# A change to a kernel

A Trainium2 kernel in raw Bass. Each change is traced through the code before it is run; then its result is given, and at the end why.

## The inputs

From the reference program:

~~~python
D_MODEL = 1024
BATCH = 1
SEQ = 256
DEPTH = 2
HEAD_DIM = 64
MIX_WIDTH = D_MODEL
MOBA_HEADS = 6
MLSTM_HEADS = 4
SWA_Q_HEADS = 6
SWA_KV_HEADS = 2
MOBA_WIDTH = MOBA_HEADS * HEAD_DIM
MLSTM_WIDTH = MLSTM_HEADS * HEAD_DIM
SWA_Q_WIDTH = SWA_Q_HEADS * HEAD_DIM
SWA_KV_WIDTH = SWA_KV_HEADS * HEAD_DIM
MOBA_BLOCK = 256
MOBA_TOPK = 3
MOBA_Q_CHUNK = 64
MLSTM_CHUNK = 64
CONV_WIDTH = 4
SWA_WINDOW = 128
ROPE_THETA = 10000.0
D_FF = 4 * D_MODEL
NORM_EPS = 1e-6
IN_SPLITS = (MOBA_WIDTH, MOBA_WIDTH, MOBA_WIDTH, SWA_Q_WIDTH, SWA_KV_WIDTH, SWA_KV_WIDTH, 2 * MLSTM_WIDTH, MLSTM_WIDTH, MLSTM_WIDTH, MLSTM_HEADS, MLSTM_HEADS)
IN_WIDTH = sum(IN_SPLITS)
GRID_W = 64
CTX_LEN = 256
N_Q_HEADS = 8
N_KV_HEADS = 2
GQA_GROUP = N_Q_HEADS // N_KV_HEADS
ATTN_WIDTH = N_Q_HEADS * HEAD_DIM
KV_WIDTH = N_KV_HEADS * HEAD_DIM
CONV_GROUPS = 4
CONV_WIDTH_2 = CONV_GROUPS * 64
CONV_K = 3
FOURIER_GROUPS = 4
FOURIER_GROUP_DIM = 64
N_BRANCHES = 3
D_FF_2 = 4 * D_MODEL
Q_BLOCK = 128
def setup_inputs(seed=0):
    out = dict(first_inputs(seed))
    for name, value in second_inputs(seed + 1).items():
        if name != "x":
            out[name + "_2"] = value
    return out
def setup_inputs(seed=0):
    import zlib
    import numpy as np
    out = dict(_drawn_inputs(seed))
    spreads = {}
    factors = {'conv_b': 4.109,
     'igate_b': 41.654,
     'mlstm_norm': 4.577,
     'moba_q_norm': 8.0,
     'moba_k_norm': 8.0,
     'swa_q_norm': 8.0,
     'swa_k_norm': 8.0,
     'swa_sinks': 3.645,
     'ctx_2': 8.0,
     'c_ctx_2': 3.045,
     'b_mod_2': 4.688,
     'g_norm1_2': 4.441,
     'g_norm2_2': 3.526,
     'g_q_2': 8.0,
     'g_k_2': 8.0}
    for name, (base, spread) in spreads.items():
        noise = np.random.default_rng([zlib.crc32(name.encode()), seed]).standard_normal(out[name].shape)
        drawn = base * np.exp(spread * noise) if base else spread * noise
        out[name] = __import__('jax').numpy.asarray(drawn.astype(out[name].dtype))
    for name, factor in factors.items():
        out[name] = (out[name] * factor).astype(out[name].dtype)
    return out
~~~

## The kernel

This version passes the check below. Parts that the changes do not touch are left out, as marked.

~~~python
from contextlib import ExitStack
import numpy as np
import concourse.bass as bass
from concourse import mybir
F32 = mybir.dt.float32
F32R = mybir.dt.float32r
ALU = mybir.AluOpType
ACT = mybir.ActivationFunctionType
AX_X = mybir.AxisListType.X
P = 128
D = 1024
KT = D // P
S = 256
NT = S // P
DEPTH = 2
# ... lines 16 to 53 left out
class Layer:
    def __init__(self, l):
# ... lines 56 to 60 left out
        self.m_mlp = Slot(self.c_o + 4, True)
        self.c_mlp = self.m_mlp.next
        self.end = self.c_mlp + 32
LAYERS = []
for _l in range(DEPTH):
    LAYERS.append(Layer(_l))
class Pass:
    def __init__(self, p):
        self.p, self.layer, self.stream = p, (0, 0, 1)[p], (1, 0, 0)[p]
# ... lines 70 to 77 left out
        self.m_mlp = Slot(self.c_o + 4, not mini)
        self.c_mlp = self.m_mlp.next
        self.end = self.c_mlp + 32
        self.g = GR1 * DEPTH + GR2 * p + mini
        self.u = UC1 * DEPTH + UC2 * p
        self.t = 12 * DEPTH + 14 * p + 4 * mini
        self.src = 3 * DEPTH + 4 * p + mini
        self.norm = 2 * DEPTH + 2 * p + mini
        self.pow = 5 * DEPTH + 3 * p + 2 * mini
        self.mlp = DEPTH + p
# ... lines 88 to 94 left out
assert Slot.made == DEPTH * 6
NO_SLOT = Slot(0, False)
class Early:
    def __init__(self, q, mini):
        self.q, self.stream = q, 1 if mini else q.stream
        self.src, self.t, self.norm, self.pow = ((q.src - 1, q.t - 4, q.norm - 1, q.pow - 2) if mini else
                                                 (q.src, q.t, q.norm, q.pow))
EARLY = {DEPTH - 1: Early(PASSES[0], False), PASSES[0].mlp: Early(PASSES[1], False), PASSES[1].mlp: Early(PASSES[2], True)}
NARROW = [k.c_in for k in LAYERS]
K_ID, K_ONE, K_TRI = 0, 128, 256
# ... lines 105 to 110 left out
def shape_constants():
# ... lines 112 to 116 left out
    low = np.float32(-1e30)
    causal = np.where(i[None, :] > i[:, None], low, 0)
    window = np.where(i[None, :] <= i[:, None], low, 0)
# ... lines 120 to 145 left out
def build(nc, a, out):
    with ExitStack() as ctx:
        at = [16512]
        def sb(name, shape, dt=F32, where=None):
            size = 4 * int(np.prod(shape[1:]))
            offset = at[0] if where is None else where
            if where is None:
                at[0] += (size + 31) // 32 * 32
            return nc.alloc_sbuf_tensor_at(name, shape, dt, offset=offset)
# ... lines 155 to 163 left out
        at_yn = at[0]
# ... lines 165 to 168 left out
        GN = sb("GN", [P, DEPTH, 4, DH])
# ... lines 170 to 174 left out
        CT = sb("CT", [P, K_W])
        PAR = sb("PAR", [P, 256])
        MOD = sb("MOD", [P, DEPTH, 48, 2])
        MN = sb("MN", [P, DEPTH, ML_H * DH])
        IFB = sb("IFB", [P, DEPTH, 2 * ML_H])
        SK = sb("SK", [P, DEPTH, SWA_H])
        NSK = sb("NSK", [P, DEPTH, SWA_H])
        GQ2 = sb("GQ2", [P, DEPTH, 2, DH])
# ... lines 183 to 203 left out
        SCL = sb("SCL", [P, DEPTH, 2, KT, 2])
# ... lines 205 to 214 left out
        PTM = sb("PTM", [P, 3, ML_H, P])
        V65 = sb("V65", [P, NT, ML_H, DH + 1], F32, at_ah)
        PR0 = sb("PR0", [P, P], F32, at_z)
        PR1 = sb("PR1", [P, P], F32, at_z + 512)
        ROWS = sb("ROWS", [P, 2, 512], F32, at_yn)
        TMP = sb("TMP", [P, 2, 512], F32, at_pm)
        U2 = sb("U2", [P, 2, 512], F32, at_pm)
        RL = sb("RL", [P, 2, 512], F32, at_pt)
        DG = sb("DG", [P, NT, ML_H, P], F32, at_ptm)
        SG = sb("SG", [P, 4, S], F32, at_ptm)
        SO = sb("SO", [P, NT, ML_H * DH], F32, at_ptm)
        HIDH = sb("HIDH", [P, 2, 4, S], F32R, at_z)
        HIDL = sb("HIDL", [P, 2, 4, S], F32R, at_z + 8192)
        GA = sb("GA", [P, NT, 3 * D], F32, at_z)
        ZN = sb("ZN", [P, NT, 1024], F32, at_z + 24576)
        M2 = sb("M2", [P, NT, D], F32, at_z + 24576)
        A12 = sb("A12", [P, 2, 2, S], F32, at_yn)
        YA = sb("YA", [P, NT, 512], F32, at_yn + 4096)
        UB = sb("UB", [P, 3, 2, S], F32, at_pm)
        TM = sb("TM", [P, 2, 512], F32, at_pt)
        DGB = sb("DGB", [P, 8, P], F32, at_pt)
        at_end = at[0]
        at[0] = at_scratch
        CTX = sb("CTX", [P, NT, D])
        QK2 = sb("QK2", [P, NT, 12, DH])
        at_qt2 = at[0]
        QT2 = sb("QT2", [P, 4, S])
        KTB = sb("KTB", [P, 2, 2 * S])
        VB = sb("VB", [P, 2 * NT, P])
        GTB = sb("GTB", [P, D], F32, at_qt2)
        CXP = sb("CXP", [P, 2, S + 2])
        YC = sb("YC", [P, 2, S])
        YF = sb("YF", [P, 2, S])
        at[0] = max(at_end, at[0])
        assert at[0] <= nc.sbuf_usable_end, at[0]
        IDM = CT[:, K_ID:K_ID + P]
        ONES = CT[:, K_ONE:K_ONE + P]
        TRI = CT[:, K_TRI:K_TRI + P]
        PS = ctx.enter_context(nc.psum_tensor("PS", [P, 8, 512], F32))
        s_cst = sem("constants_loaded")
        s_row = sem("parameter_rows_loaded")
        s_xin = sem("x_loaded")
# ... lines 257 to 346 left out
        s_gt = sem("gate_rows")
# ... lines 348 to 365 left out
        def chunks1(l):
# ... lines 367 to 378 left out
            yield from mod_chunks(LAYERS[l].m_mlp)
# ... lines 380 to 382 left out
        def chunks2(q):
# ... lines 384 to 400 left out
            yield from mod_chunks(q.m_mlp)
# ... lines 402 to 406 left out
        def scaled_by(e):
            return norm_scale(e.q, 0, e.stream)
        def norm_scale(q, n, stream):
            return (lambda k: SCL[:, q.layer, n, k, stream:stream + 1],
                    lambda k: MOD[:, q.layer, M_SH[n] + k, stream:stream + 1])
# ... lines 412 to 416 left out
        def _(sp):
# ... lines 418 to 438 left out
            for l in range(DEPTH):
# ... lines 440 to 454 left out
        def _(pool):
# ... lines 456 to 461 left out
            for l in range(DEPTH):
                for j, width in enumerate((2, 24, 2 * (NQK - 12), 8, 2)):
                    rsqrt(5 * l + j, width)
            pool.wait_ge(s_src, 3 * DEPTH - 1)
# ... lines 466 to 474 left out
        def _(act):
# ... lines 476 to 497 left out
            def parameters():
                act.wait_ge(s_par, 1)
                cast(PAR[:, 0:120], PS[:, 6, 0:120])
                cast(PAR[:, 128:236], PS[:, 7, 0:108]).then_inc(s_parc, 1)
                act.wait_ge(s_parc, 1)
            def silu_c():
                nc.scalar.activation(SGC[:, :], PAR[:, 64:80], ACT.Sigmoid).then_inc(s_cs, 1)
# ... lines 505 to 514 left out
            def sum_squares(src, free=None, m=NO_SLOT):
                for half in range(2):
                    if half:
                        spare(m, 0)
# ... lines 519 to 525 left out
            def high(n, scale=None, shift=None, steps=range(4)):
                for s in steps:
                    act.wait_ge(s_tp, n + s - steps[0] + 1)
# ... lines 529 to 543 left out
                        cast(dst, TMP[:, s % 2, :]).then_inc(s_thi, 1)
            def copy_group(pair, c, dst, n):
                act.wait_ge(s_used, c + 1 + HL_N)
                for t in range(NT):
                    last = cast(dst[:, t, :], PS[:, 2 * pair + t, 0:n])
                last.then_inc(s_gfree, 1)
            def spare(m, j):
                if m.here:
                    ahead(m.c + j)
            def rows_out(m, banks):
                if m.here:
                    for j in range(2):
                        act.wait_ge(s_used, m.c + 2 * j + 2 + HL_N)
                        cast(ROWS[0:4, j, :], PS[0:4, banks[j], :]).then_inc(s_mrow, 1)
                    ahead(m.c + 2)
                    ahead(m.c + 3)
            def mlp(q, c, u):
                e = EARLY.get(q)
# ... lines 562 to 567 stand in the diff
                            sum_squares(CTX if e.stream else X)
                        if e and i == 3 and j == 5:
                            act.wait_ge(s_hl, 16 * q + 16)
                            act.wait_ge(s_scl, 2 * e.q.layer + 1)
                            high(e.t, *scaled_by(e), steps=(0, 1))
                        if e and i == 3 and j > 5:
                            high(e.t + j - 4, *scaled_by(e), steps=(j - 4,))
                        if j < 4:
                            act.wait_ge(s_used, c + 8 * i + j + 1 + HL_N)
                            nc.scalar.activation(RL[:, j % 2, :], PS[:, 4 + (u + j) % 2, :], ACT.Relu).then_inc(s_rl, 1)
                            act.wait_ge(s_rl, 16 * q + 4 * i + j + 1)
                            nc.scalar.activation(HIDH[:, j // 2, 2 * (j % 2):2 * (j % 2) + 2, :].rearrange("p a n -> p (a n)"),
                                                 RL[:, j % 2, :], ACT.Square).then_inc(s_hh, 1)
            for l in range(DEPTH):
                L = LAYERS[l]
                c0, g0, u0, t0, h0 = L.c_in, GR1 * l, UC1 * l, 3 * l, 12 * l
                if l == 0:
                    act.wait_ge(s_xin, 16)
# ... lines 586 to 591 left out
                spare(L.m_in, 1)
                high(4 * t0, lambda k: PAR[:, 8 * l + k:8 * l + k + 1])
# ... lines 594 to 598 left out
                for k in range(12):
# ... lines 600 to 630 left out
                    if k == 11:
                        copy_group(1, c0 + k, Z[:, :, Z_LV:Z_GATE], 512)
                        act.wait_ge(s_gfree, g0 + 8)
                        cast(V65[:, :, :, DH:DH + 1], ONES[:, 0:NT * ML_H].rearrange("p (t h d) -> p t h d", t=NT, d=1))
# ... lines 635 to 683 left out
                spare(L.m_o, 0)
                spare(L.m_o, 1)
                high(4 * t0 + 4)
# ... lines 687 to 689 left out
                sum_squares(X, g0 + 8 + 2, L.m_mlp)
                spare(L.m_mlp, 1)
                high(4 * t0 + 8, lambda k: PAR[:, 16 + 8 * l + k:17 + 8 * l + k])
                rows_out(L.m_mlp, (0, 2))
# ... lines 694 to 698 left out
            def gate_rows(n, banks):
                act.wait_ge(s_gt, n + 1)
                cast(GTB[:, 0:512], PS[:, banks[0], :])
                cast(GTB[:, 512:1024], PS[:, banks[1], :]).then_inc(s_gtc, 1)
            for q in PASSES:
                c0, g0, R = q.c_in, q.g, CTX if q.stream else X
                if q.mini:
# ... lines 706 to 712 left out
                    spare(q.m_in, 0)
                if q.p == 0:
                    spare(q.m_in, 0)
                spare(q.m_in, 1)
                if q.mini:
                    high(q.t, *norm_scale(q, 0, q.stream))
# ... lines 719 to 724 left out
                for k in range(19):
# ... lines 726 to 743 left out
                    if k == 6:
# ... lines 745 to 748 left out
                        cast(VB[:, 2 * q.stream:2 * q.stream + 2, :], ZN[:, :, N_V:1024])
# ... lines 750 to 762 left out
                    if k == 10:
# ... lines 764 to 770 left out
                        keys_out(q.qk, qt0 + 2, q.stream)
                    for v in units(k):
                        if v < 16:
                            h, t = divmod(v, 2)
                            n = 256 if q.stream else 512
                            act.wait_ge(s_n2, q.att + v + 1)
                            act.wait_ge(s_t2, q.att + v + 1)
                            nc.scalar.activation(PM[:, v % 2, 0:n], PS[:, 4 + v % 2, 0:n], ACT.Exp,
                                                 bias=NM2[:, h, t:t + 1], accum_out=SM2[:, h, t:t + 1]).then_inc(s_e2, 1)
                        if v >= 4:
                            h, t = divmod(v - 4, 2)
                            act.wait_ge(s_o2, q.att + v - 4 + 1 + 2)
                            cast(YA[:, t, DH * h:DH * h + DH], PS[:, 2 + v % 2, 0:DH]).then_inc(s_oe2, 1)
                for k in range(19, 23):
                    ahead(c0 + k)
                    if k == 19:
                        high(q.t + 4, steps=(2, 3))
                spare(q.m_o, 0)
                spare(q.m_o, 1)
                high(q.t + 6)
                gate_rows(2 * q.p, (2, 3))
                rows_out(q.m_o, (4, 5))
                for k in range(4):
                    ahead(q.c_o + k)
                sum_squares(R, g0 + 17 + 2, q.m_mlp)
# ... lines 796 to 802 stand in the diff
                act.wait_ge(s_gfree, LP.g + GR2 - 1 + half + 2)
                cols = slice(512 * half, 512 * half + 512)
                act.dma_start(out[0].rearrange("(t p) d -> p t d", p=P)[:, :, cols], X[:, :, cols]).then_inc(s_out, 16)
            act.wait_ge(s_out, 32)
        @block.vector
        def _(dve):
            chain = [0]
            def link(ins):
                chain[0] += 1
                ins.then_inc(s_dv, 1)
                dve.wait_ge(s_dv, chain[0])
            tt, ts, stt = nc.vector.tensor_tensor, nc.vector.tensor_scalar, nc.vector.scalar_tensor_tensor
            for s, n in ((s_lo, RAW_N), (s_used, HL_N), (s_gfree, 2), (s_ufree, 2), (s_tlo, 2), (s_qtc, 2), (s_sm, 2), (s_pt, 2), (s_pe, 2), (s_o, 2), (s_oe, 2),
                         (s_qc2, 2), (s_e2, 2), (s_t2, 2), (s_p2, 2), (s_o2, 2), (s_oe2, 2)):
                dve.sem_inc(s, n)
            def split(c):
                dve.wait_ge(s_hi, c + 1)
                n = chunk_words(c)
# ... lines 821 to 825 left out
            def norm(n, m, src):
                dve.wait_ge(s_ss, n + 1)
                stt(MS[:, 0:2], SSQ[:, 0, :], EPS, SSQ[:, 1, :], ALU.add, ALU.add).then_inc(s_ms, 1)
# ... lines 829 to 832 left out
            def low(n, scale=None, shift=None, steps=range(4)):
                for s in steps:
                    d = 2 * s
                    hi = AH[:, d:d + 2, :].rearrange("p a n -> p (a n)").bitcast(F32)
                    lo = AL[:, d:d + 2, :].rearrange("p a n -> p (a n)")
                    dve.wait_ge(s_thi, n + s - steps[0] + 1)
                    full = PS[:, 6 + s % 2, :] if scale is None else TMP[:, s % 2, :]
                    if scale is not None and shift is not None and vector_scales(s, shift):
                        for j in range(2):
                            last = ts(TMP[:, s % 2, 256 * j:256 * j + 256], PS[:, 6 + s % 2, 256 * j:256 * j + 256],
                                      scale(d + j), shift(d + j), ALU.mult, ALU.add)
                        link(last)
                    if scale is not None and shift is None:
                        for j in range(2):
                            last = stt(lo[:, 256 * j:256 * j + 256], PS[:, 6 + s % 2, 256 * j:256 * j + 256],
                                       scale(d + j), hi[:, 256 * j:256 * j + 256], ALU.mult, ALU.subtract)
                        last.then_inc(s_tlo, 1)
                    else:
                        tt(lo, full, hi, ALU.subtract).then_inc(s_tlo, 1)
# ... lines 852 to 864 left out
            def spare(m, *js):
                if m.here:
                    for j in js:
                        ahead(m.c + j)
            def mod_out(m, banks):
                if m.here:
                    for j in range(2):
# ... lines 872 to 874 left out
                        tt(MOD[:, l, k:k + 4, :], PS[:, banks[j], 0:8].rearrange("p (c s) -> p c s", s=2),
                           PAR[:, 128 + 48 * l + k:132 + 48 * l + k].unsqueeze(2).to_broadcast((P, 4, 2)),
                           ALU.add).then_inc(s_modc, 1)
            def norm_scales(l, n):
                dve.wait_ge(s_modc, 12 * l + 4 + 6 * n)
                g = PAR[:, 32 + 16 * n + 8 * l:40 + 16 * n + 8 * l].unsqueeze(2).to_broadcast((P, KT, 2))
                last = stt(SCL[:, l, n, :, :], MOD[:, l, M_SC[n]:M_SC[n] + 8, :], 1.0, g, ALU.add, ALU.mult)
# ... lines 882 to 885 left out
            def mlp(q, c, u, m):
                e = EARLY.get(q)
                for i in range(4):
                    for j in range(8):
                        ahead(c + 8 * i + j)
                        if e and i == 2 and j == 4:
                            if e.stream:
                                norm_scales(e.q.layer, 0)
                            norm(e.norm, e.pow, CTX if e.stream else X)
                        if e and i == 3 and j == 5:
                            low(e.t, *scaled_by(e), steps=(0, 1))
                        if e and i == 3 and j > 5:
                            low(e.t + j - 4, *scaled_by(e), steps=(j - 4,))
                        if j < 4:
# ... lines 900 to 902 left out
                            stt(U2[:, j % 2, :], PS[:, 4 + (u + j) % 2, :], 0.0, RL[:, j % 2, :], ALU.max,
# ... lines 904 to 912 left out
            low(0, lambda k: PAR[:, k:k + 1])
# ... lines 914 to 918 left out
            tt(CS[:, :, :].rearrange("p s k -> p (s k)"), PAR[:, 64:80], SGC[:, :], ALU.mult).then_inc(s_cs, 1)
# ... lines 920 to 922 left out
            for l in range(DEPTH):
                L = LAYERS[l]
                c0, g0, u0, t0, h0 = L.c_in, GR1 * l, UC1 * l, 3 * l, 12 * l
                if l:
                    spare(L.m_in, 0)
                    norm(2 * l, 5 * l, X)
                    spare(L.m_in, 1)
                    low(4 * t0, lambda k: PAR[:, 8 * l + k:8 * l + k + 1])
                    spare(L.m_in, 2, 3)
# ... lines 932 to 941 left out
                def qk_norm(r):
                    q, z, n, gains = parts(r)
                    dve.wait_ge(s_rs, 5 * l + 2 + r)
                    rs = RS[:, 0:2 * n].rearrange("p (t h) -> p t h", t=NT).unsqueeze(3)
                    link(tt(q, z, rs.to_broadcast((P, NT, n, DH)), ALU.mult))
                    for i, (h1, h2) in enumerate(gains):
                        qh = QK[:, :, h1:h2, :]
                        g = GN[:, l:l + 1, 2 * r + i:2 * r + i + 1, :].to_broadcast((P, NT, h2 - h1, DH))
                        last = tt(qh, qh, g, ALU.mult)
                    link(last)
                def qk_sin(r):
                    q, z, n, _ = parts(r)
                    sin = CT[:, K_R1 + 64:K_R1 + 128].rearrange("p (t h d) -> p t h d", t=NT, h=1)
                    b = sin.to_broadcast((P, NT, n, 32))
                    tt(z[:, :, :, 0:32], q[:, :, :, 32:64], b, ALU.mult)
                    link(tt(z[:, :, :, 32:64], q[:, :, :, 0:32], b, ALU.mult))
                def qk_cos(r):
# ... lines 959 to 961 left out
                    link(tt(q2, q2, cos.to_broadcast((P, NT, 2 * n, 32)), ALU.mult))
                    tt(q[:, :, :, 0:32], q[:, :, :, 0:32], z[:, :, :, 0:32], ALU.subtract)
                    tt(q[:, :, :, 32:64], q[:, :, :, 32:64], z[:, :, :, 32:64], ALU.add).then_inc(s_qk, 1)
                def convolve(*js):
                    wc = lambda j, q: PAR[:, 80 + 16 * l + 4 * j + q:81 + 16 * l + 4 * j + q]
                    for j in js:
                        for q in range(4):
                            if j == 0:
                                last = ts(CV[:, q, :], XP[:, q, 0:S], wc(0, q), PAR[:, 112 + 4 * l + q:113 + 4 * l + q],
                                          ALU.mult, ALU.add)
                            else:
                                last = stt(CV[:, q, :], XP[:, q, j:j + S], wc(j, q), CV[:, q, :], ALU.mult, ALU.add)
# ... lines 974 to 977 left out
                for k in range(12):
                    if k < 12 - len(late):
                        ahead(c0 + k)
                    if k == 1:
                        dve.wait_ge(s_gfree, g0 + 3)
                        link(tt(G8[:, :, :], Z[:, :, Z_GATE:ZW], IFB[:, l:l + 1, :].to_broadcast((P, NT, 8)), ALU.add))
                        stt(GT1[:, :, :], f, -1.0, f, ALU.mult, ALU.min).then_inc(s_ga, 1)
                        mod_out(L.m_in, (2, 3))
                    if k == 2:
                        dve.wait_ge(s_gl, l + 1)
                        stt(GT2[:, :, :], f, 0.0, GT1[:, :, :], ALU.min, ALU.subtract).then_inc(s_lf, 1)
                    if k == 3:
# ... lines 990 to 992 left out
                        for t in range(NT):
                            last = tt(DG[:, t, :, :], IDM.unsqueeze(1).to_broadcast((P, ML_H, P)),
                                      ES[:, t, :].unsqueeze(2).to_broadcast((P, ML_H, P)), ALU.mult)
# ... lines 996 to 1000 left out
                    if k == 5:
                        dve.wait_ge(s_eb, l + 1)
                        for j in range(3):
                            m = (zero_m if j == 1 else caus).unsqueeze(1).to_broadcast((P, ML_H, P))
# ... lines 1005 to 1008 left out
                    if k == 6:
                        link(tt(RMX[:, 1, :], RMX[:, 1, :], RMX[:, 2, :], ALU.max))
                        link(ts(RR[:, :, :], RMX[:, 0:2, :], 0.0, None, ALU.max))
                        for j in range(3):
                            last = tt(ME[:, j, :, :], ME[:, j, :, :],
                                      RR[:, (j + 1) // 2, :].unsqueeze(2).to_broadcast((P, ML_H, P)), ALU.subtract)
# ... lines 1015 to 1032 left out
                for j in range(3):
                    for b in range(2):
                        m = ME[:, j, b:ML_H:2, :]
                        col = 256 * (j % 2)
                        last = stt(m, PS[:, 4 * (j // 2) + b, col:col + 256].rearrange("p (h n) -> p h n", h=2), ISC, m,
                                   ALU.mult, ALU.mult)
                last.then_inc(s_mp, 1)
                def divide(col, h1):
                    link(nc.vector.reciprocal(RIN[:, h1:h1 + 6, :], SUM[:, h1:h1 + 6, :]))
                    y = YN[:, :, col:col + 6 * DH].rearrange("p t (h d) -> p t h d", h=6)
                    return tt(y, y, RIN[:, h1:h1 + 6, :].rearrange("p h t -> p t h").unsqueeze(3)
                              .to_broadcast((P, NT, 6, DH)), ALU.mult)
                hm = HM[:, :, :].rearrange("p t (h d) -> p t h d", h=ML_H)
                for h in range(13):
# ... lines 1047 to 1073 left out
                    if h == 7:
# ... lines 1075 to 1078 left out
                        link(stt(GT1[:, :, :], DEN[:, :, :], -1.0, DEN[:, :, :], ALU.mult, ALU.max))
                        link(tt(DEN[:, :, :], GT1[:, :, :], GT2[:, :, :], ALU.max))
                        link(nc.vector.reciprocal(DEN[:, :, :], DEN[:, :, :]))
                        link(tt(hm, o[:, :, :, 0:DH], DEN[:, :, :].unsqueeze(3).to_broadcast((P, NT, ML_H, DH)),
# ... lines 1083 to 1091 left out
                    if h == 10:
                        dve.wait_ge(s_rs, 5 * l + 4)
                        link(tt(hm, hm, RS[:, 0:8].rearrange("p (t h) -> p t h", t=NT).unsqueeze(3)
                                .to_broadcast((P, NT, ML_H, DH)), ALU.mult))
                        tt(YN[:, :, MOBA_H * DH:(MOBA_H + ML_H) * DH], HM[:, :, :],
                           MN[:, l:l + 1, :].to_broadcast((P, NT, ML_H * DH)), ALU.mult)
                    if h == 11:
                        dve.wait_ge(s_oe, h0 + 6 + 2)
                        divide(0, 0)
                    if h == 12:
                        tt(SKE[:, :, :], NB[:, 6:12, :], SK[:, l, :].unsqueeze(2).to_broadcast((P, 6, 2)),
                           ALU.add).then_inc(s_ske, 1)
                dve.wait_ge(s_e, h0 + 12)
                dve.wait_ge(s_sko, l + 1)
                link(tt(SUM[:, 6:12, :], SUM[:, 6:12, :], SKE[:, :, :], ALU.add))
                dve.wait_ge(s_oe, h0 + 12 + 2)
                divide(DH * (MOBA_H + ML_H), 6).then_inc(s_src, 1)
                spare(L.m_o, 0, 1)
                low(4 * t0 + 4)
                spare(L.m_o, 2, 3)
                for k in range(4):
                    ahead(L.c_o + k)
                    if k == 0:
                        mod_out(L.m_o, (4, 5))
                    if k % 2:
# ... lines 1117 to 1124 stand in the diff
                    add_group(L.c_mlp + 30 + half, half)
            norm_scales(0, 1)
            dve.wait_ge(s_pad, 1)
            def head_squares(q, n, h1):
                dve.wait_ge(s_sq2, n + 1)
                w = NT * (10 - h1)
                link(nc.vector.tensor_reduce(MS[:, 0:w].rearrange("p (t h) -> p t h", t=NT), QK2[:, :, h1:10, :],
                                             AX_X, ALU.add))
                ts(MS[:, 0:w], MS[:, 0:w], 1.0 / DH, EPS, ALU.mult, ALU.add).then_inc(s_ms, 1)
            def head_norm(q, m, h1, signal):
                dve.wait_ge(s_rs, m + 1)
                w = NT * (10 - h1)
                z = ZN[:, :, N_Q + DH * h1:N_V].rearrange("p t (h d) -> p t h d", d=DH)
                rs = RS[:, 0:w].rearrange("p (t h) -> p t h", t=NT).unsqueeze(3)
                link(tt(QK2[:, :, h1:10, :], z, rs.to_broadcast((P, NT, 10 - h1, DH)), ALU.mult))
                for i, (a1, a2) in enumerate(((h1, 8), (8, 10))):
                    if a1 < a2:
                        h = QK2[:, :, a1:a2, :]
                        last = tt(h, h, GQ2[:, q.layer:q.layer + 1, i:i + 1, :].to_broadcast((P, NT, a2 - a1, DH)),
                                  ALU.mult)
                last.then_inc(s_qk2, 1) if signal else link(last)
            def gate_diagonals(q, n, factor):
                gt = MOD[:, q.layer, M_GT[n]:M_GT[n] + 8, q.stream]
                last = stt(DGB[:, :, :], gt.unsqueeze(2).to_broadcast((P, 8, P)), factor,
                           IDM.unsqueeze(1).to_broadcast((P, 8, P)), ALU.mult, ALU.mult)
                last.then_inc(s_dgb, 1)
            for q in PASSES:
                c0, g0, R = q.c_in, q.g, CTX if q.stream else X
                if q.mini:
                    ahead(q.c - 1)
                    norm(q.norm, q.pow - 1, R)
                    spare(q.m_in, 0)
                    head_squares(q, q.qk - 1, 8)
                    head_norm(q, q.pow, 8, True)
                    spare(q.m_in, 1)
                    low(q.t, *norm_scale(q, 0, q.stream))
                    spare(q.m_in, 2, 3)
                else:
                    spare(q.m_in, 0, 1, 2, 3)
                for k in range(19):
                    ahead(c0 + k)
                    if k == 0:
                        mod_out(q.m_in, q.mod_banks)
                        if q.mini:
# ... lines 1169 to 1173 left out
                    if k == 3:
                        dve.wait_ge(s_ufree, q.u + 3 + 2)
                        link(tt(CXP[:, :, 1:1 + S], UB[:, 1, :, :], UB[:, 2, :, :], ALU.mult))
                        wc = lambda j, b: PAR[:, 224 + 6 * q.layer + 2 * j + b:225 + 6 * q.layer + 2 * j + b]
# ... lines 1178 to 1180 left out
                    if k in (4, 5):
                        for b in range(2):
                            last = stt(YC[:, b, :], CXP[:, b, k - 3:k - 3 + S], wc(k - 3, b), YC[:, b, :], ALU.mult,
# ... lines 1184 to 1187 left out
                    if k == 7:
                        head_squares(q, q.qk, 0)
                        head_norm(q, q.pow + 1, 0, q.stream == 1)
                    if k == 8 and q.stream == 0:
# ... lines 1192 to 1195 left out
                        b = sin.to_broadcast((P, NT, 10, 32))
# ... lines 1197 to 1199 left out
                        link(tt(q2, q2, cos.to_broadcast((P, NT, 20, 32)), ALU.mult))
                        tt(qk[:, :, :, 0:32], qk[:, :, :, 0:32], z[:, :, :, 0:32], ALU.subtract)
                        tt(qk[:, :, :, 32:64], qk[:, :, :, 32:64], z[:, :, :, 32:64], ALU.add).then_inc(s_qk2, 1)
                    for v in units(k):
                        n = 256 if q.stream else 512
# ... lines 1205 to 1215 left out
                for t in range(NT):
                    y = YA[:, t, :].rearrange("p (h d) -> p h d", h=QH)
                    last = tt(y, y, RN2[:, :, t].unsqueeze(2).to_broadcast((P, QH, DH)), ALU.mult)
                last.then_inc(s_src, 1)
                for k in range(19, 23):
                    b, halfs = ((0, (0, 1)), (1, (0, 1)), (2, (0,)), (2, (1,)))[k - 19]
                    ahead(c0 + k)
                    for half in halfs:
# ... lines 1224 to 1228 left out
                        for t in range(NT):
                            ga = GA[:, t, D * b + 512 * half:D * b + 512 * half + 512]
                            dst = M2[:, t, cols] if b == 0 else TM[:, t, :]
                            last = stt(dst, ga, 1.0, PS[:, 2 * half + t, :], ALU.add, ALU.mult)
# ... lines 1233 to 1236 left out
                                last = tt(M2[:, t, cols], M2[:, t, cols], TM[:, t, :], ALU.add)
                            if b == 2 and half == 1:
                                last.then_inc(s_src, 1)
                            else:
                                link(last)
                    if k == 19:
                        low(q.t + 4, steps=(2, 3))
                dve.wait_ge(s_src, q.src + 3)
                gate_diagonals(q, 0, 0.5)
                spare(q.m_o, 0, 1)
                low(q.t + 6)
                spare(q.m_o, 2, 3)
                dve.wait_ge(s_gtc, 2 * q.p + 1)
                for k in range(4):
                    ahead(q.c_o + k)
                    if k == 0:
                        mod_out(q.m_o, (4, 5))
                    if k % 2:
# ... lines 1255 to 1265 stand in the diff
                    add_group(q.c_mlp + 30 + half, half, R, GTB, g0 + 17 + half)
        @block.tensor
        def _(pe):
            mm = nc.tensor.matmul
            pe.wait_ge(s_cst, 16 * N_CONST)
            nc.tensor.transpose(PS[:, 6, 0:120], PR0[0:120, :], IDM[0:120, 0:120])
            nc.tensor.transpose(PS[:, 7, 0:108], PR1[0:108, :], IDM[0:108, 0:108]).then_inc(s_par, 1)
            pe.wait_ge(s_parc, 1)
            def transposes(source, n, src, steps=range(4), m=NO_SLOT, banks=(4, 5), first=0, free=0):
                if m.here:
                    for j in range(3):
                        if free and j != 1:
                            pe.wait_ge(s_gfree, free - (j == 0))
                        mod_chunk(m, j, banks)
                pe.wait_ge(s_src, source + 1)
                for s in range(len(steps)):
                    if m.here and s == 2:
                        mod_chunk(m, 3, banks)
# ... lines 1284 to 1300 left out
            def tokens_out(c, k, bank, kt, n, ah, al, first, last, ts=None, tile=0):
                arrived(c)
                hi, lo = slot(k, kt, n)
                for t in range(NT):
                    o = PS[:, bank + t, 0:n]
                    for j in range(kt):
# ... lines 1307 to 1309 left out
                        mm(o, th, hi[:, j, :], start=first and j == 0, stop=False)
                        mm(o, th, lo[:, j, :], start=False, stop=False)
                        ins = mm(o, tl, hi[:, j, :], start=False, stop=last and j == kt - 1)
                ins.then_inc(s_used, 1)
            def features_out(c, k, bank, ah, al, ts=None):
                arrived(c)
                hi, lo = slot(k, KT, 256)
                for q in range(2):
                    o = PS[:, bank, 256 * q:256 * q + 256]
                    for j in range(KT):
# ... lines 1320 to 1322 left out
                        mm(o, wh, ah[:, j, :], start=j == 0, stop=False)
                        mm(o, wh, al[:, j, :], start=False, stop=False)
                        ins = mm(o, wl, ah[:, j, :], start=False, stop=j == KT - 1)
# ... lines 1326 to 1333 left out
            def mod_chunk(m, j, banks):
                arrived(m.c + j)
                hi, lo = slot(m.c + j, 4, 512)
                for k in range(4):
                    w, o = C4[:, 4 * (j % 2) + k, :], PS[0:4, banks[j // 2], :]
                    mm(o, w, hi[:, k, :], start=j % 2 == 0 and k == 0, stop=False)
                    last = mm(o, w, lo[:, k, :], start=False, stop=j % 2 == 1 and k == 3)
                last.then_inc(s_used, 1)
            def mod_columns(m, banks):
                if m.here:
                    for j in range(2):
                        pe.wait_ge(s_mrow, m.g + j + 1)
                        for k in range(4):
                            last = mm(PS[:, banks[j], 2 * k:2 * k + 2], ROWS[0:4, j, 128 * k:128 * k + 128], SEL[:, :],
                                      start=True, stop=True)
                        last.then_inc(s_mcol, 1)
            def mod_done(m):
                if m.here:
                    pe.wait_ge(s_modc, m.g + 2)
            def mlp(q, c, u, m, ts):
                e = EARLY.get(q)
                for i in range(4):
                    for j in range(4):
                        pe.wait_ge(s_ufree, u + 4 * i + j + 1)
                        features_out(c + 8 * i + j, c + 8 * i + j, 4 + (u + j) % 2, AH, AL,
                                     ts if i == 0 and j == 0 else None)
                        if i == 0 and j == 0:
# ... lines 1361 to 1366 stand in the diff
                        b = j // 2
                        pe.wait_ge(s_hl, 16 * q + 4 * i + 2 * b + 2)
                        tokens_out(c + 8 * i + 4 + j, c + 8 * i + 4 + j, 2 * (j % 2), 4, 512, HIDH[:, b, :, :],
                                   HIDL[:, b, :, :], i == 0 and b == 0, i == 3 and b == 1)
                        if e and i == 3 and j < 3:
                            transposes(e.src, e.t + j + (j > 0), YN, ((0, 1), (2,), (3,))[j], first=j + (j > 0))
            for l in range(DEPTH):
                L = LAYERS[l]
                c0, g0, u0, t0, h0 = L.c_in, GR1 * l, UC1 * l, 3 * l, 12 * l
                pe.wait_ge(s_ufree, u0 + 2)
                pe.wait_ge(s_gfree, g0 + 2)
                ts = transposes(t0, 4 * t0, YN, m=L.m_in, banks=(2, 3))
                tokens_out(c0, 0, 0, KT, 8, AH, AL, True, True, ts)
                for j in range(2):
                    pe.wait_ge(s_ufree, u0 + j + 1)
                    features_out(c0 + 1 + j, 1 + j, 4 + j, AH, AL)
                    if j == 0:
                        mod_columns(L.m_in, (2, 3))
                mod_done(L.m_in)
                for k in range(3, 12):
# ... lines 1387 to 1392 left out
                    if k == 3:
                        pe.wait_ge(s_lf, l + 1)
                        mm(PS[:, 6, 0:4], TRI, GT2[:, 0, :], start=True, stop=True)
                        mm(PS[:, 6, 4:8], ONES, GT2[:, 0, :], start=True, stop=False)
                        mm(PS[:, 6, 4:8], TRI, GT2[:, 1, :], start=False, stop=True).then_inc(s_b, 1)
                    if k == 4:
                        pe.wait_ge(s_dg, l + 1)
                        for t in range(NT):
                            last = mm(PS[:, 6 + t, :], ONES, DG[:, t, :, :].rearrange("p h n -> p (h n)"), start=True,
# ... lines 1402 to 1406 left out
                for j, (t, s) in enumerate(((0, 0), (1, 0), (1, 1))):
                    for h in range(ML_H):
                        r = 64 * (h % 2)
                        col = 256 * (j % 2) + 128 * (h // 2)
                        last = mm(PS[:, 4 * (j // 2) + h % 2, col:col + 128], CV[r:r + 64, h // 2, 128 * t:128 * t + 128],
# ... lines 1412 to 1433 left out
                def scores(h):
# ... lines 1435 to 1442 left out
                    mm(PS[:, h % 2, 0:128], q[:, 0:128], k[:, 0:128], start=True, stop=True)
                    mm(PS[:, h % 2, 128:384], q[:, 128:256], k, start=True, stop=True).then_inc(s_s, 1)
# ... lines 1445 to 1451 left out
                def values(h):
# ... lines 1453 to 1457 left out
                    mm(o[:, 0:64], p[:, 0:128], v[:, 0, :], start=True, stop=True)
                    mm(o[:, 64:128], p[:, 128:256], v[:, 0, :], start=True, stop=False)
                    mm(o[:, 64:128], p[:, 256:384], v[:, 1, :], start=False, stop=True).then_inc(s_o, 1)
                for h in range(14):
# ... lines 1462 to 1483 left out
                    if h == 6:
                        pe.wait_ge(s_v65, l + 1)
                        for n in range(ML_H):
                            o0, o1 = PS[:, 6, 65 * n:65 * n + 65], PS[:, 7, 65 * n:65 * n + 65]
                            mm(o0, PTM[:, 0, n, :], V65[:, 0, n, :], start=True, stop=True)
                            mm(o1, PTM[:, 1, n, :], V65[:, 0, n, :], start=True, stop=False)
                            last = mm(o1, PTM[:, 2, n, :], V65[:, 1, n, :], start=False, stop=True)
# ... lines 1491 to 1493 left out
                ts = transposes(t0 + 1, 4 * t0 + 4, YN, m=L.m_o)
                pe.wait_ge(s_gfree, g0 + 6 + 1)
                half_group(L.c_o, L.c_o, 0, 0, ts=ts)
                mod_columns(L.m_o, (4, 5))
                half_group(L.c_o + 1, L.c_o + 1, 0, 1, ts=ts)
                mod_done(L.m_o)
                group(g0 + 7, L.c_o + 2, L.c_o + 2)
                ts = transposes(t0 + 2, 4 * t0 + 8, YN, m=L.m_mlp, banks=(0, 2), free=g0 + 8 + 2)
                mlp(l, L.c_mlp, u0 + 2, L.m_mlp, ts)
            def turn_heads(n, steps):
                for j, (h, bank) in enumerate(steps):
                    pe.wait_ge(s_qc2, n + j + (2 if len(steps) == 1 or j == 2 else 1))
                    for k in range(2):
                        for t in range(NT):
                            last = nc.tensor.transpose(PS[:, bank, 256 * k + 128 * t:256 * k + 128 * t + 128],
                                                       QK2[:, t, h + 2 * k:h + 2 * k + 2, :].rearrange("p h d -> p (h d)"),
                                                       IDM)
                    last.then_inc(s_qt2, 1)
            def gate_rows(n, banks):
                pe.wait_ge(s_dgb, n + 1)
                for j in range(2):
                    last = mm(PS[:, banks[j], :], ONES, DGB[:, 4 * j:4 * j + 4, :].rearrange("p k n -> p (k n)"),
                              start=True, stop=True)
                last.then_inc(s_gt, 1)
            for q in PASSES:
                c0, g0 = q.c_in, q.g
                qt0 = 3 * q.p + (1 if q.mini else 0)
                if q.mini:
                    pe.wait_ge(s_gfree, g0 - 1 + 1)
                    tokens_out(q.c - 1, q.c - 1, 0, KT, 256, AH, AL, True, True, q.t - 4)
                ts = q.t
                if q.mini:
                    transposes(q.src, q.t, YN, m=q.m_in, banks=q.mod_banks, free=g0 + 2)
                elif q.m_in.here:
                    for j in range(MODC):
                        pe.wait_ge(s_gfree, g0 + 1 + j // 2)
                        mod_chunk(q.m_in, j, q.mod_banks)
                for k in range(3):
                    pe.wait_ge(s_ufree, q.u + k + 1)
                    features_out(c0 + k, c0 + k, 4 + (q.u + k) % 2, AH, AL, None if k else ts)
                    if k == 0 and q.mini:
                        pe.wait_ge(s_qw2, q.qk)
                        turn_heads(qt0 - 1, ((8, 6),))
# ... lines 1537 to 1547 left out
                for f in range(2):
                    for b in range(2):
                        for t in range(NT):
                            tab = CT[:, K_CL + 2 * S * f + S * t:K_CL + 2 * S * f + S * t + S]
                            last = mm(PS[:, 6 + f, 256 * b:256 * b + 256], ZN[:, t, N_F + 128 * b:N_F + 128 * b + 128],
                                      tab, start=t == 0, stop=t == NT - 1)
                last.then_inc(s_fa, 1)
                for k in range(7, 19):
# ... lines 1556 to 1558 left out
                    if k == 7:
                        pe.wait_ge(s_fac, q.p + 1)
                        for b in range(2):
                            for f in range(2):
                                last = mm(PS[:, 6, 256 * b:256 * b + 256], CT[:, K_BD + 128 * f:K_BD + 128 * f + 128],
# ... lines 1564 to 1570 left out
                    n = 256 if q.stream else 512
                    for v in units(k):
                        if v < 16:
# ... lines 1574 to 1576 left out
                            mm(PS[:, 4 + v % 2, 0:n], QT2[r:r + 64, h // 2, 128 * t:128 * t + 128],
                               KTB[r:r + 64, 0 if h // 4 == h % 2 else 1, 2 * S - n if q.stream else 0:2 * S],
# ... lines 1579 to 1586 left out
                        if v >= 4:
# ... lines 1588 to 1590 left out
                            for j in range(n // 128):
                                last = mm(PS[:, 2 + v % 2, 0:DH], PTS[:, v % 2, 128 * j:128 * j + 128],
                                          VB[:, j + 2 * q.stream, DH * (h // 4):DH * (h // 4) + DH],
# ... lines 1594 to 1596 left out
                for b in range(2):
# ... lines 1598 to 1600 left out
                    for half in range(2):
# ... lines 1602 to 1604 left out
                        for t in range(NT):
                            for j in range(2):
                                o, cols = PS[:, 2 * half + t, :], slice(512 * half, 512 * half + 512)
                                th, tl = (w[:, 2 * b + j, 128 * t:128 * t + 128] for w in (AH, AL))
                                mm(o, th, hi[:, j, cols], start=j == 0, stop=False)
                                mm(o, th, lo[:, j, cols], start=False, stop=False)
                                last = mm(o, tl, hi[:, j, cols], start=False, stop=j == 1)
                        last.then_inc(s_used if half else s_bg, 1)
                    if b == 0:
                        ts = transposes(q.src + 1, q.t + 4, YA, (2, 3))
                tile_split(ts, 2)
                for half in range(2):
                    pe.wait_ge(s_gfree, g0 + 13 + half + 1)
                    c = c0 + 21 + half
                    tokens_out(c, c, 2 * half, 4, 512, AH[:, 4:8, :], AL[:, 4:8, :], True, True)
                ts = transposes(q.src + 2, q.t + 6, M2, m=q.m_o)
                pe.wait_ge(s_gfree, g0 + 15 + 2)
                gate_rows(2 * q.p, (2, 3))
                for half in range(2):
                    if half == 1:
                        pe.wait_ge(s_gtc, 2 * q.p + 1)
                    pe.wait_ge(s_gfree, g0 + 15 + half + 1)
                    for h in range(2):
                        half_group(q.c_o + 2 * half + h, q.c_o + 2 * half + h, half, h, ts=None if half else ts)
                        if half == 0 and h == 0:
                            mod_columns(q.m_o, (4, 5))
# ... lines 1631 to 1637 stand in the diff
          "swa_q_norm", "swa_k_norm", "swa_sinks", "w_out", "ln2", "w_up", "w_down", "c_2", "ctx_2", "c_ctx_2",
          "w_mod_2", "b_mod_2", "g_norm1_2", "g_norm2_2", "w_in_2", "w_conv_2", "g_q_2", "g_k_2", "w_conv_out_2",
          "w_four_out_2", "w_attn_out_2", "w_o_2", "w_ff1_2", "w_ff2_2"]
def kernel(**inputs):
    import concourse.bacc as bacc
    from concourse.bass_utils import run_bass_kernel_spmd
    nc = bacc.Bacc("TRN2", target_bir_lowering=False, num_devices=1)
    arrays, args = {}, {}
    for name in INPUTS:
        v = np.ascontiguousarray(inputs[name])
        arrays[f"in_{name}"] = v
        args[name] = nc.dram_tensor(f"in_{name}", v.shape, mybir.dt.from_np(v.dtype), kind="ExternalInput").ap()
    table = shape_constants()
    arrays["constants"] = table
    args["constants"] = nc.dram_tensor("constants", table.shape, F32, kind="ExternalInput").ap()
    pairs = np.tile(np.eye(2, dtype=np.float32), (2, 1))
    arrays["selector"] = pairs
    args["selector"] = nc.dram_tensor("selector", pairs.shape, F32, kind="ExternalInput").ap()
# ... lines 1656 to 1658 left out
~~~

## The check

Each version is built for the chip and then run in the instruction-level simulator with its race detector on. The run must end, and the outputs must be finite and agree with the reference within bounds. A version can fail by a data race, a semaphore race, a deadlock, NaN or inf, wrong values, a read of memory that it has not written, or a refusal by the build. The simulator fills memory that was never written with NaN and refuses most reads of bytes that still belong to an earlier tile. The race detector takes semaphore waits and drains, with what follows from them, as order. Queue order serves between TensorE's matmuls and transposes, except in the row-tile case below; on another engine it does not order a compute instruction's write after an earlier compute instruction's read, whatever the distance. It also counts as data races, when nothing orders them, two engines on one PSUM bank and 32-partition quadrant, reads included; two matmuls from different row tiles of one tiling mode into one bank and quadrant; and two Pool instructions in which different Q7 cores both read or both write the same 16 partitions, the cores being counted from each operand's start partition. A wait on an engine's compute instruction covers its earlier compute instructions. Most reads of SBUF or PSUM bytes last written under another tensor's name are refused, padding included.

## Change 1, to the kernel above

~~~diff
--- before.py
+++ after.py
@@ -562,6 +562,8 @@
                 for i in range(4):
                     for j in range(8):
                         ahead(c + 8 * i + j)
+                        if i == 0 and j == 3 and q >= DEPTH:
+                            gate_rows(2 * (q - DEPTH) + 1, (1, 3))
                         if e and i == 2 and j == 4:
                             if e.q.p == 0:
                                 act.wait_ge(s_ctx, 16)
@@ -796,7 +798,6 @@
                 spare(q.m_mlp, 1)
                 act.wait_ge(s_scl, 2 * q.layer + 2)
                 high(q.t + 10, *norm_scale(q, 1, q.stream))
-                gate_rows(2 * q.p + 1, (1, 3))
                 rows_out(q.m_mlp, (0, 2))
                 mlp(q.mlp, q.c_mlp, q.u + 3)
             for half in range(2):
@@ -1117,8 +1118,9 @@
                         add_group(L.c_o + k, k // 2)
                 spare(L.m_mlp, 0)
                 norm(2 * l + 1, 5 * l + 4, X)
+                low(4 * t0 + 8, lambda k: PAR[:, 16 + 8 * l + k:17 + 8 * l + k], steps=(0, 1))
                 spare(L.m_mlp, 1)
-                low(4 * t0 + 8, lambda k: PAR[:, 16 + 8 * l + k:17 + 8 * l + k])
+                low(4 * t0 + 10, lambda k: PAR[:, 16 + 8 * l + k:17 + 8 * l + k], steps=(2, 3))
                 spare(L.m_mlp, 2, 3)
                 mlp(l, L.c_mlp, u0 + 2, L.m_mlp)
                 for half in range(2):
@@ -1255,11 +1257,12 @@
                         add_group(q.c_o + k, k // 2, R, GTB, g0 + 15 + k // 2)
                 spare(q.m_mlp, 0)
                 norm(q.norm + 1, q.pow + 2, R)
+                low(q.t + 10, *norm_scale(q, 1, q.stream), steps=(0, 1))
+                spare(q.m_mlp, 1)
+                low(q.t + 12, *norm_scale(q, 1, q.stream), steps=(2, 3))
+                spare(q.m_mlp, 2, 3)
                 dve.wait_ge(s_gfree, g0 + 17 + 2)
                 gate_diagonals(q, 1, 1.0)
-                spare(q.m_mlp, 1)
-                low(q.t + 10, *norm_scale(q, 1, q.stream))
-                spare(q.m_mlp, 2, 3)
                 mlp(q.mlp, q.c_mlp, q.u + 3, q.m_mlp)
                 dve.wait_ge(s_gtc, 2 * q.p + 2)
                 for half in range(2):
@@ -1361,6 +1364,8 @@
                             mod_columns(m, (0, 2))
                         if i == 0 and j == 1:
                             mod_done(m)
+                        if i == 0 and j == 2 and q >= DEPTH:
+                            gate_rows(2 * (q - DEPTH) + 1, (1, 3))
                     if i == 0 and q >= DEPTH:
                         pe.wait_ge(s_gtc, 2 * (q - DEPTH) + 2)
                     for j in range(4):
@@ -1631,7 +1636,6 @@
                 mod_done(q.m_o)
                 ts = transposes(q.src + 3, q.t + 10, YN, m=q.m_mlp, banks=(0, 2), free=g0 + 17 + 2)
                 pe.wait_ge(s_gfree, g0 + 17 + 2)
-                gate_rows(2 * q.p + 1, (1, 3))
                 mlp(q.mlp, q.c_mlp, q.u + 3, q.m_mlp, ts)
 N_CONST, N_ROWS = 12, 11
 INPUTS = ["x", "ln1", "w_in", "conv_w", "conv_b", "igate_b", "fgate_b", "mlstm_norm", "moba_q_norm", "moba_k_norm",
~~~

### Trace

1. Hunks, in order.
 - ACT `mlp`: adds `gate_rows(2 * (q - DEPTH) + 1, (1, 3))` at i=0, j=3 for passes. It waits s_gt, reads PSUM banks 1 and 3, writes GTB and increments s_gtc.
 - ACT pass body: removes the same call, which stood before `rows_out` and `mlp`.
 - DVE layer: `low` is cut into steps (0,1) and (2,3), with `spare(m,1)` between them (AL, s_thi, s_tlo).
 - DVE pass: the same cut, and `gate_diagonals` (DGB, s_dgb) goes after all of `low`.
 - PE `mlp`: adds `gate_rows` after `features_out` for j=2 (reads DGB, writes banks 1 and 3, increments s_gt).
 - PE pass body: removes it from before `mlp`.

2. Index of the moved call. `self.mlp = DEPTH + p`, so q - DEPTH = p and the argument is 2p+1, the value removed. The `s_gtc` waits of 2p+2 still match the second increment of each pass.

3. Counts of the split `low`. The wait is `n + s - steps[0] + 1`. For steps (0,1) with n = 4*t0+8 the waits are 4*t0+9 and +10. For (2,3) with n = 4*t0+10 they are +11 and +12. ACT's single `high(4 * t0 + 8, ...)` gives the same four. Passes use q.t+10 and q.t+12, which also continue. Step s picks AH/AL columns and bank 6 + s%2 as before.

4. Does `spare(m,1)` after the first half starve PE? PE runs `mod_chunk` 0, 1 and 2 before the transposes, so `low` step 0 needs chunk 2 split already. The body of `ahead` is left out. The old order ran `mod_chunk(m, 3)` at s==2 while DVE had only done spares 0 and 1 before its complete `low`, so a lookahead of at least 2 follows. Then chunk 2 is split by spare 0 at the latest, and chunk 3 by spare 1, before steps 2 and 3. No cycle appears.

5. PSUM banks 1 and 3. PE passes `pe.wait_ge(s_gfree, g0 + 17 + 2)` before `mlp`, so the previous groups have been evacuated. `features_out` uses banks 4 and 5, `mod_columns` banks 0 and 2. `tokens_out` starts after `pe.wait_ge(s_gtc, 2 * (q - DEPTH) + 2)`, which covers ACT's reads.

6. Wait cycle at j=3? ACT waits s_gt before its RL work for j=3. PE reaches `gate_rows` after `features_out` j=2, which needs s_ufree u+3. With two initial increments, that depends on work for j=0, which ACT does earlier. DVE issues `gate_diagonals` before its `mlp`. That wait resolves.

7. The bytes of DGB. `DGB = sb("DGB", [P, 8, P], F32, at_pt)` is 4096 bytes per partition. `RL = sb("RL", [P, 2, 512], F32, at_pt)` is also 4096 bytes at the same offset. So RL[:,0,:] is DGB[:,0:4,:], and RL[:,1,:] is DGB[:,4:8,:]. In the old version ACT waited s_gt inside `gate_rows` before entering `mlp`, so DGB had been written and read before any RL write. That wait now sits at j=3.

8. First pass, i=0, j=0. ACT waits `s_used >= c + 1 + HL_N` and then writes RL[:,0,:]. Does that imply DVE's DGB write has finished? `s_used` comes from `features_out`, which needs AH/AL; DVE signals these through s_tlo in `low`, now before `gate_diagonals`. Its s_ufree count u+1 is covered by the initial increments and earlier work. The printed `s_dgb` wait is only in PE's `gate_rows`, after j=2. So DVE's DGB write and ACT's RL write to the same bytes have no order between them.

9. Could weight streaming order them? DVE's next `ahead(c)` follows `gate_diagonals`, but the j=0 product uses a chunk split earlier. The body of `ahead` is unseen; no printed line supplies such an edge.

10. Onward: at j=1 ACT writes RL[:,1,:] after the s_used of j=1, while PE runs j=2 and then reads DGB[:,4:8,:]. PE's s_ufree u+3 covers j=0, not j=1, so this write and read are unordered as well. RL[:,0,:] will normally have replaced DGB[:,0:4,:] by then, so PE would meet bytes last written as RL, and a gate computed from them would be wrong.

11. Weighing: counts, banks and waits hold, but the DGB/RL overlap lost its order. The earliest conflict is ACT's j=0 RL write against DVE's DGB write, before PE's stale read under another name is reached. That write is unordered on every schedule, so a data race is the forecast, with the refused read the next candidate.

Verdict before the run: it fails with a data race (chance of passing: 4 in 100).

### Result

The version read memory that it had not written, or went out of bounds.

~~~text
RuntimeError: Attempt to read data for sbuf tensor RL_106 (id: 63) accessed memory that's potentially conflicting with
  - DGB_119 (line 154, 
~~~

## Trying a fix

Steps 7 and 8 found this: RL_106 and DGB_119 share the bytes at at_pt, and the refused access is a read of RL after DGB took them; 154 is likely the allocation line, and the message is cut there. DGB needs bytes idle through the early MLP, such as GA's tail.

~~~diff
--- before.py
+++ after.py
@@ -233,5 +233,5 @@
         UB = sb("UB", [P, 3, 2, S], F32, at_pm)
         TM = sb("TM", [P, 2, 512], F32, at_pt)
-        DGB = sb("DGB", [P, 8, P], F32, at_pt)
+        DGB = sb("DGB", [P, 8, P], F32, at_z + 16384)
         at_end = at[0]
         at[0] = at_scratch
~~~

HIDH and HIDL end at at_z + 16384 and M2 starts at at_z + 24576, so DGB's 4096 bytes avoid both and RL. DVE has consumed GA before either diagonal write, and ACT waits s_gt before later GA writes. No space is added. Left-out users of that range, such as a scratch output or Z, are the risk; an ordering formerly supplied by the early s_gt wait is another. GA's lifetime makes the place likely sound. Chance of passing: 85 in 100.

The patched version passed the check.

The run confirms that the patched version passes; it was not run on a chip. The patch cures the fault: `DGB` and `RL` no longer share bytes, and the late `gate_rows` and both split `low` calls stay. It gives up nothing of the change, and moves the first gate's diagonals too. That no left-out tensor conflicts at `at_z + 16384` was a guess, which this run supports. The split `low` was not tested alone.

## Why change 1 failed

The rule that decides the case is the check's: most reads of SBUF bytes last written under another tensor's name are refused. DVE writes the diagonals before its own `stt` into `U2`, which reads `RL`, so an `RL` half written first is overwritten before that read. The message does not say which read was refused. In the passing kernel ACT's early `s_gt` wait came first: PE had used `DGB` before any `RL` write of that MLP.

A chip would be harmed: the architecture page of the Trainium skill says engines are ordered only by semaphores, and each order loses data, either `RL` values or at least half of the gate diagonals (chip not run).

The trace in hindsight. Steps 7 to 9 found the overlap and the lost order. Step 11 names a pair of writes that is really unordered, but its forecast missed: "a data race is the forecast, with the refused read the next candidate". It assumed the race report would come first, though the check also refuses most reads of bytes last written under another name.

Step 10 followed only one order: "RL[:,0,:] will normally have replaced DGB[:,0:4,:] by then". DVE still has `spare(q.m_mlp, 2, 3)` and the diagonal write to do after the last `low`, so its write can come second. Trying both orders gives a refused read in each, which pointed to a refusal like the one that the run reported.

To carry over. When a wait moves later past writes to a tensor that shares its offset with another, try both orders of the two writes and see which read meets the other's name. Where every order gives such a read, weigh a refused read at least as highly as a race report.
